# A change to a kernel

A Trainium2 kernel in raw Bass. Each change is traced through the code before it is run; then its result is given, and at the end why.

## The inputs

From the reference program:

~~~python
D_MODEL = 1024
BATCH = 1
SEQ = 512
DEPTH = 2
P_DIM = 256
D_FF = 2816
ML_HEADS = 4
ML_QK_DIM = 64
ML_V_DIM = 128
ML_CHUNK = 64
SW_Q_HEADS = 8
SW_KV_HEADS = 2
SW_HEAD_DIM = 64
WINDOW = 128
REL_BUCKETS = 32
REL_MAX_DIST = 128
EPS = 1e-6
ML_QK_W = ML_HEADS * ML_QK_DIM
ML_V_W = ML_HEADS * ML_V_DIM
SW_Q_W = SW_Q_HEADS * SW_HEAD_DIM
SW_KV_W = SW_KV_HEADS * SW_HEAD_DIM
SPLITS = (ML_QK_W, ML_QK_W, ML_V_W, ML_V_W, ML_HEADS, ML_HEADS, SW_Q_W, SW_KV_W, SW_KV_W, D_MODEL, D_MODEL)
D_IN = 2 * ML_QK_W + 2 * ML_V_W + 2 * ML_HEADS + SW_Q_W + 2 * SW_KV_W + 2 * D_MODEL
CHUNK = 128
D_MIX = D_MODEL
GMLP_HEADS = 4
GMLP_HEAD_DIM = 64
GMLP_W = GMLP_HEADS * GMLP_HEAD_DIM
SSD_HEADS = 6
SSD_HEAD_DIM = 64
SSD_W = SSD_HEADS * SSD_HEAD_DIM
SSD_GROUPS = 2
SSD_STATE = 64
SSD_CONV = 4
SSD_XBC = SSD_W + 2 * SSD_GROUPS * SSD_STATE
MLA_HEADS = 6
MLA_NOPE = 64
MLA_ROPE = 32
MLA_V = 64
MLA_W = MLA_HEADS * MLA_V
MLA_Q_RANK = 384
MLA_KV_RANK = 256
ROPE_BASE = 10000.0
def setup_inputs(seed=0):
    out = dict(first_inputs(seed))
    for name, value in second_inputs(seed + 1).items():
        if name != "x":
            out[name + "_2"] = value
    return out
def setup_inputs(seed=0):
    import zlib
    import numpy as np
    out = dict(_drawn_inputs(seed))
    spreads = {}
    factors = {'b_igate': 64.0,
     'q_norm': 6.9,
     'k_norm': 5.016,
     'sinks': 8.0,
     'ple_norm': 3.348,
     'norm_mix_g_2': 3.145,
     'gmlp_v_norm_g_2': 8.0,
     'gmlp_b_s_2': 8.0,
     'ssd_conv_b_2': 3.773,
     'ssd_norm_g_2': 18.49,
     'mla_q_norm_g_2': 8.0,
     'mla_kv_norm_g_2': 8.0,
     'norm_mlp_g_2': 2.956,
     'final_norm_g_2': 7.833,
     'ssd_d_2': 8.0}
    for name, (base, spread) in spreads.items():
        noise = np.random.default_rng([zlib.crc32(name.encode()), seed]).standard_normal(out[name].shape)
        drawn = base * np.exp(spread * noise) if base else spread * noise
        out[name] = __import__('jax').numpy.asarray(drawn.astype(out[name].dtype))
    for name, factor in factors.items():
        out[name] = (out[name] * factor).astype(out[name].dtype)
    return out
~~~

## The kernel

This version passes the check below. Parts that the changes do not touch are left out, as marked.

~~~python
from contextlib import ExitStack
import concourse.bass as bass
from concourse import mybir
F32 = mybir.dt.float32
F32R = mybir.dt.float32r
BF16 = mybir.dt.bfloat16
ALU = mybir.AluOpType
ACT = mybir.ActivationFunctionType
AX = mybir.AxisListType
P = 128
S = 512
D = 1024
KT = D // P
NT = S // P
EPS = 1e-6
NEG = -1e30
# ... lines 17 to 19 left out
SW_H = 8
# ... lines 21 to 50 left out
R_FFN1, R_MIX, R_FFN2, R_PLE, R_MLOUT, R_QN, R_KN, R1 = 0, 8, 16, 24, 32, 36, 37, 38
Q_MIX, Q_MLP, Q_CQ, Q_CKV, Q_SSD, Q_GV, Q_CB, Q_CW, R2 = 0, 8, 16, 19, 21, 24, 26, 31, 51
# ... lines 53 to 56 left out
TOEP = 384
TOEP_REP = P // SW_H
# ... lines 59 to 70 left out
def program(nc, a):
    ctx = ExitStack()
    with ctx:
# ... lines 74 to 82 left out
        def sem(name):
            return ctx.enter_context(nc.semaphore(name))
        p2 = place("p2", [P, 2 * R2 + KT])
        small = place("small", [P, 64])
        g_first = small[:, 48:48 + KT]
# ... lines 88 to 92 left out
        p1 = place("p1", [P, 2 * R1])
        assert cursor[0] <= 9 * 2048, cursor[0]
        cursor[0] = 9 * 2048
        x_sb = place("x_sb", [P, KT, S])
# ... lines 97 to 101 left out
        tmp_all = place("tmp_all", [P, 4, S])
        tmp = [tmp_all[:, n, :] for n in range(4)]
# ... lines 104 to 106 left out
        acc = place("acc", [P, S])
        var = place("var", [P, S])
        const = place("const", [P, CONSTS])
        ones = place("ones", [P, P])
# ... lines 111 to 132 left out
        x_tok = at_kb("x_tok", 0, [P, NT, D])
        rows1 = at_kb("rows1", 16, [R1, 2, P])
        rows2 = at_kb("rows2", 17, [R2, 2, P])
        rows3 = at_kb("rows3", 18, [KT, P])
        onehot = at_kb("onehot", 19, [33, TOEP])
        rel = at_kb("rel", 21, [33, SW_H])
        rel_wide = at_kb("rel_wide", 22, [33, SW_H, TOEP_REP])
        toep = place("toep", [P, TOEP], offset=bias_at)
# ... lines 141 to 193 left out
        mask_qs = const[:, C_MQS:C_MQS + P]
        mask_sq = const[:, C_MSQ:C_MSQ + P]
        tri_st = const[:, C_TRI:C_TRI + P]
        bank = [ctx.enter_context(nc.psum_tensor(f"bank{n}", [P, S], F32)) for n in range(4)]
# ... lines 198 to 204 stand in the diff
            v_turned v_copied c_turned c_copied bc_ready bc_copied w_ready sc_ready p_ready pv_done abs_done
            head_done num_sq ml_ss ml_inv ml_rs ml_bc ml_bc_read mo_done ha_rounded ha_ready
            qk_squared qk_ss qk_inv qk_rs qk_bc qk_bc_read kk_copied
            lg_ready lg_read mx_ready ex_ready pn_ready pt_ready pt_copied o_ready o_done
            sig_done mixed_ready p_landed p_turned pt_split sg_done half_read ple_added kr_landed
# ... lines 210 to 221 left out
        def tiles_out(B, L, t, i=None, step=0):
            return at(L, B.tiles, B.base_tile + t + 1 + TILE_BANKS, i, step)
        def tiles_in(B, L, t, i=None, step=0):
# ... lines 225 to 231 left out
        def _(sp):
            def load(B, L, n, view, src, i=None, step=0):
                need = sp.lower_val(at(L, B.slabs, B.base_slab + n + 1, i, step))
                sp.dma_start(view(raw[n % RAW_SLOTS]), src).wait_op(s.split_done, need, "sem-ge")\
# ... lines 236 to 245 left out
            sp.dma_start(ident, a["const_pack"][:, C_IDENT:C_IDENT + P]).then_inc(s.setup_first, 16)
            for t in range(NT):
                sp.dma_start(x_tok[:, t, :], a["x"][0, t * P:(t + 1) * P, :]).then_inc(x_landed[t], 16)
# ... lines 249 to 265 left out
            with sp.Fori(0, 2) as L:
                ffn(L, a["ffn1_wi"], a["ffn1_wo"], S_FFN1)
                sp.wait_ge(s.toep_out, 16)
                need = sp.lower_val(tiles_out(Block1, L, T_FFN1 + 43))
                sp.dma_start(bias[:], bass.AP(scratch.tensor, P - 1, [[TOEP - 1, P], [P * TOEP, SW_H], [1, 2 * P]]))\
                  .wait_op(s.tile_evacuated, need, "sem-ge").then_inc(s.toep_in, 16)
# ... lines 272 to 278 left out
                sp.dma_start(sinks_now[:], a["sinks"][bass.ds(L, 1), :].to_broadcast([P, SW_H])).then_inc(s.small_landed, 16)
# ... lines 280 to 298 left out
            with sp.Fori(0, 2) as L:
# ... lines 300 to 303 left out
                for u, tile in enumerate(ORDER2):
                    if u == 4:
                        need = sp.lower_val(at(L, B.tiles, B.base_tile + TILE_BANKS))
                        sp.dma_start(ws_raw[:], a["gmlp_w_s_2"][bass.ds(L, 1)].rearrange("l h t s -> t (l h) s"))\
                          .wait_op(s.tile_evacuated, need, "sem-ge").then_inc(s.ws_landed, 16)
# ... lines 309 to 365 left out
        def _(gp):
            gp.memset(ones[:], 1.0).then_inc(s.consts_ready, 1)
            gp.drain()
            gp.memset(rel[32:33, :], 1.0)
            gp.sem_inc(s.split_done, RAW_SLOTS)
            gp.sem_inc(s.slab_used, AHEAD)
            gp.sem_inc(s.tile_evacuated, TILE_BANKS)
            gp.sem_inc(s.gate_split, 1)
            gp.wait_ge(s.setup_rel, 2 * 16)
            gp.drain()
            gp.tensor_copy(rel_wide[:], rel[:, :, None].to_broadcast([33, SW_H, TOEP_REP])).then_inc(s.consts_ready, 1)
            total = 2 * (B1_SLABS + B2_SLABS)
            with gp.Fori(0, total // SPLIT_SLOTS) as n:
                for j in range(SPLIT_SLOTS):
                    gp.wait_ge(s.hi_ready, n * SPLIT_SLOTS + j + 1)
                    for half in range(2):
# ... lines 382 to 388 stand in the diff
                pe.wait_ge(s.split_done, at(L, B.slabs, B.base_slab + n + 1 + RAW_SLOTS, i, step))
                return wh[n % SPLIT_SLOTS], wl[n % SPLIT_SLOTS]
            def open_tile(B, L, t, i=None, step=0):
                pe.wait_ge(s.tile_evacuated, at(L, B.tiles, B.base_tile + t + 1, i, step))
                return bank[(B.base_tile + t) % TILE_BANKS]
            def three(out, ah, al, bh, bl, first, last, new=False):
                one = pe.matmul(out, ah, bh, start=first, stop=False)
                if new:
                    one.then_inc(s.slab_used, 1)
                pe.matmul(out, ah, bl, start=False, stop=False)
                return pe.matmul(out, al, bh, start=False, stop=last)
            def unit(B, L, n, t, rh, rl, i=None, step=0, tstep=None, wait_k=None, width=P, kts=KT, c0=0, pitch=P,
                     new=True, inc=1, part_ready=s.xl_ready):
                tstep = step if tstep is None else tstep
                if new:
                    take_slab(B, L, n, i, step)
                out = open_tile(B, L, t, i, tstep)
                h, l = wh[n % SPLIT_SLOTS], wl[n % SPLIT_SLOTS]
                for k in range(kts):
# ... lines 408 to 411 left out
                    if new and k == 0:
                        first.then_inc(s.slab_used, 1)
# ... lines 414 to 417 left out
                last.then_inc(s.tile_ready, inc)
                return last
            def xl_wait(B, L, k):
                base = B.base_norm * KT
                return lambda kt: at(L, B.norms * KT, base + k * KT + kt + 1)
# ... lines 423 to 436 stand in the diff
                        for kt in range(4 * half, 4 * half + 4):
                            if u == 0:
                                pe.wait_ge(s.xl_ready, ready(kt))
                            c = kt * P
                            last = three(out, h[:, c:c + P], l[:, c:c + P], xh[:, kt, :], xl[:, kt, :], kt == 0,
                                         kt == KT - 1, new=kt == 4 * half and (u > 0) == (half > 0))
                        if half:
# ... lines 444 to 478 stand in the diff
                for half in range(2):
                    n0, t0 = n + 2 * FT + half * (FT // 2), t + 2 * FT + 4 * half
                    def down(q, i=None):
                        take_slab(Block1, L, n0 + q, i, 4)
# ... lines 483 to 485 left out
                        for kk_ in range(2):
                            kt = 2 * q + kk_ if i is None else i * 8 + (2 * q + kk_)
                            first, end = i is None and q == 0 and kk_ == 0, q == FT // 2 - 1 and kk_ == 1
                            for d in range(4):
                                if first:
                                    open_tile(Block1, L, t0 + d)
                                out = bank[(t0 + d) % TILE_BANKS][:]
# ... lines 493 to 495 left out
                                if end:
                                    last.then_inc(s.tile_ready, 1)
# ... lines 498 to 501 left out
                    for q in range(9, FT // 2):
                        down(q)
                        if k == 2 and half == 0 and q == 9:
                            pe.wait_ge(s.p_landed, at(L, 16, 16))
                            for c in range(2):
                                for m in range(NT):
                                    last = turn(mb[:, c, m * P:(m + 1) * P], p_tok[:, m, c * P:(c + 1) * P])
                            last.then_inc(s.p_turned, 1)
            def mlstm(L):
                pe.wait_ge(s.setup_const, 2 * 16)
# ... lines 512 to 522 left out
                pe.wait_ge(s.tile_evacuated, tiles_out(Block1, L, T_IN + 7))
# ... lines 524 to 537 left out
                def minus_m(pair):
# ... lines 539 to 547 left out
                    else:
                        pe.matmul(B4, sel4[:], var[0:ML_H, :], start=True, stop=True).then_inc(s.bc_ready, 1)
# ... lines 550 to 596 left out
            def gate_unit(L, g, half=None):
# ... lines 598 to 609 left out
                if half:
                    last.then_inc(s.tile_ready, 1)
# ... lines 612 to 875 left out
            def mla(L):
# ... lines 877 to 893 left out
                def values(part):
# ... lines 895 to 897 left out
                    for t in range(NT):
# ... lines 899 to 901 left out
                        for k in range(2):
                            c, tok = k * 192, slice(t * P, (t + 1) * P)
                            first = pe.matmul(out, ckh[:, k, tok], h[:, c:c + 192], start=k == 0, stop=False)
                            if t == 0 and k == 0:
                                first.then_inc(s.slab_used, 1)
                            pe.matmul(out, ckh[:, k, tok], l[:, c:c + 192], start=False, stop=False)
                            last = pe.matmul(out, ckl[:, k, tok], h[:, c:c + 192], start=False, stop=k == 1)
                        if part:
                            last.then_inc(s.tile_ready, 1)
# ... lines 911 to 913 left out
                pe.wait_ge(s.tile_evacuated, tiles_out(B, L, T2_KVB + 6))
# ... lines 915 to 971 left out
                for part in range(2):
                    if part:
                        pe.wait_ge(s.ao_done, at(L, 3, 3))
                    for u in range(4):
# ... lines 976 to 985 left out
                        if part:
                            last.then_inc(s.tile_ready, 1)
                        elif u == 0:
                            pair_turned(2)
            for L in range(2):
# ... lines 991 to 997 left out
                for half in range(2):
# ... lines 999 to 1004 left out
                    for dh in range(2):
                        n1, t1 = n0 + HALF2 + 8 * dh, t0 + HALF2 + 4 * dh
                        def down(q, i=None):
# ... lines 1008 to 1012 left out
                            for kk_ in range(2):
                                kt = 2 * q + kk_ if i is None else i * 8 + (2 * q + kk_)
                                first, end = i is None and q == 0 and kk_ == 0, q == 7 and kk_ == 1
                                for d in range(4):
# ... lines 1017 to 1022 left out
                                    if end:
                                        last.then_inc(s.tile_ready, 2 if half and dh and d == 3 else 1)
# ... lines 1025 to 1031 left out
            pe.wait_ge(s.tile_evacuated, tiles_out(Block2, 1, T2_MLP + 2 * (HALF2 + 8) - 1))
# ... lines 1033 to 1044 left out
        def _(act):
            def round_hi(B, L, n, i=None, step=0):
                act.wait_ge(raw_landed[n % RAW_SLOTS],
                            at(L, 8 * B.slabs, 8 * (B.base_slab + n - n % 2) + 16, i, 8 * step))
                act.wait_ge(s.slab_used, at(L, B.slabs, B.base_slab + n + 1, i, step))
                if B is Block2 and n == S2_IN + U_DT:
                    act.wait_ge(s.kr_landed, at(L, 3 * 16, 3 * 16))
                if B is Block2 and i is None and S2_QB <= n < S2_OUT:
                    beside = [5 if m < S2_KVB else 1 for m in range(S2_QB, S2_OUT)]
                    k = n - S2_QB
                    act.wait_ge(q_landed[n % RAW_SLOTS], at(L, 16 * sum(beside[k % 2::2]), 16 * sum(beside[k % 2:k + 1:2])))
                act.activation(wh[n % SPLIT_SLOTS][:], raw[n % RAW_SLOTS][:], ACT.Copy).then_inc(s.hi_ready, 1)
            def ahead(B, L, n, count, i=None, step=0):
                for k in range(count):
                    if n + k + AHEAD < B.slabs:
                        round_hi(B, L, n + k + AHEAD, i, step)
            def square_half(B, L, k, half):
                act.wait_ge(s.x_final, half_no(B, L, k, half))
                if half:
                    act.wait_ge(s.ss_ready, half_no(B, L, k, 0))
                act.activation(tmp_all[:], x_sb[:, 4 * half:4 * half + 4, :], ACT.Square).then_inc(s.sq_ready, 1)
            def norm(B, L, k, n):
                if k == 0 and n is not None:
                    ahead(B, L, n, 1)
                square_half(B, L, k, 1)
# ... lines 1070 to 1072 left out
                act.activation(rstd[:], var[:], ACT.Sqrt).then_inc(s.rstd_ready, 1)
                if n is not None:
                    ahead(B, L, n + 1, 3)
            def ffn(L, k, n, t, silu0):
                norm(Block1, L, k, n)
                def pair(f, i=None):
                    act.wait_ge(s.tile_evacuated, tiles_out(Block1, L, t + 2 * f, i, 4))
# ... lines 1080 to 1085 stand in the diff
                        pair(f, i)
                        round_hi(Block1, L, n + 2 * f + 1 + AHEAD, i, 4)
                n0 = n + 2 * FT
                with act.Fori(0, 3) as i:
                    ahead(Block1, L, n0, 4, i, 4)
                square_half(Block1, L, k + 1, 0)
# ... lines 1092 to 1094 left out
            def mlstm(L):
                act.wait_ge(s.tile_evacuated, tiles_out(Block1, L, T_IN + 11))
# ... lines 1097 to 1106 left out
                act.activation(var[0:ML_H, :], ml_rows[7][:], ACT.Exp, scale=-1.0).then_inc(s.emt_done, 1)
# ... lines 1108 to 1123 left out
                for pair in range(2):
# ... lines 1125 to 1128 left out
                    for h in range(2 * pair, 2 * pair + 2):
                        act.wait_ge(s.head_done, at(L, ML_H, h + 1))
                        act.activation(tmp[h][:], mb[:, 2 + h % 2, :], ACT.Square).then_inc(s.num_sq, 1)
# ... lines 1132 to 1134 left out
                act.activation(acc[:], B5, ACT.Abs).then_inc(s.abs_done, 1)
                ahead(Block1, L, S_GATE + 5, 1)
            def swa(L):
                act.wait_ge(s.tile_evacuated, tiles_out(Block1, L, T_IN + 17))
# ... lines 1139 to 1141 left out
                act.activation(acc[:], acc[:], ACT.Sqrt).then_inc(s.ml_rs, 1)
                act.wait_ge(s.qk_inv, at(L, 1, 1))
                act.activation(var[:], var[:], ACT.Sqrt)
                act.activation(tmp[3][0:32, :], tmp[3][0:32, :], ACT.Sqrt).then_inc(s.qk_rs, 1)
                act.wait_ge(s.ml_bc_read, at(L, ML_H, ML_H))
                act.activation(hah[:], num_sb[:], ACT.Copy).then_inc(s.ha_rounded, 1)
                gates(L, 0)
                for b in range(8):
# ... lines 1150 to 1155 left out
                    act.activation(small[:, 16:20], small[:, 8:12], ACT.Exp).then_inc(s.ex_ready, 1)
# ... lines 1157 to 1159 left out
            def gates(L, branch):
                act.wait_ge(s.tile_evacuated, tiles_out(Block1, L, T_GATE + 8 * branch + 7))
# ... lines 1162 to 1171 left out
            def ple(L):
                after, La = (Block1, 1) if L == 0 else (Block2, 0)
                square_half(Block1, L, 3, 1)
                ahead(Block1, L, S_PLE, 1)
                act.wait_ge(s.tile_evacuated, tiles_out(Block1, L, T_FFN2 + 51))
                act.wait_ge(s.tile_ready, tiles_in(Block1, L, T_PLE))
                act.activation(ple_sb[:], bank[T_PLE % TILE_BANKS][:], ACT.Copy).then_inc(s.tile_evacuated, 1)
                ahead(Block1, L, S_PLE + 1, 1)
                act.wait_ge(s.inv_var, norm_no(Block1, L, 3))
                act.activation(rstd[:], var[:], ACT.Sqrt).then_inc(s.rstd_ready, 1)
                for j in range(KT):
                    if j < 3:
                        ahead(Block1, L, S_PLE + 2 + j, 1)
                    elif 4 <= j < 4 + AHEAD:
                        round_hi(after, La, j - 4)
                    act.wait_ge(s.tile_evacuated, tiles_out(Block1, L, T_PLE + 1 + j))
                    act.activation(gate_sg[:, j, :], gate_sg[:, j, :], ACT.Sigmoid).then_inc(s.sg_done, 1)
                    if j == 3:
                        ahead(Block1, L, S_PLE + 5, 1)
                        square_half(Block1, L, Block1.norms, 0)
                        ahead(Block1, L, S_PLE + 6, 1)
            act.dma_start(rows1[R_FFN1:R_FFN1 + KT, :, :], a["ffn1_norm"].rearrange("l (r c) -> r l c", c=P))\
               .then_inc(s.setup_first, 16)
            act.dma_start(rel[0:32, :], a["rel_bias"]).then_inc(s.setup_rel, 16)
            act.dma_start(onehot[:], a["onehot"]).then_inc(s.setup_rel, 16)
            for dst, r0, n, name in ((rows1, R_MIX, 8, "mix_norm"),
                                     (rows1, R_FFN2, 8, "ffn2_norm"), (rows1, R_PLE, 8, "ple_norm"),
                                     (rows2, Q_MIX, 8, "norm_mix_g_2"), (rows2, Q_MLP, 8, "norm_mlp_g_2"),
                                     (rows2, Q_CQ, 3, "mla_q_norm_g_2"), (rows2, Q_CKV, 2, "mla_kv_norm_g_2"),
                                     (rows2, Q_SSD, 3, "ssd_norm_g_2"), (rows2, Q_GV, 2, "gmlp_v_norm_g_2"),
                                     (rows2, Q_CB, 5, "ssd_conv_b_2")):
                act.dma_start(dst[r0:r0 + n, :, :], a[name].rearrange("l (r c) -> r l c", c=P)).then_inc(s.setup_rows, 16)
            act.dma_start(rows1[R_MLOUT:R_MLOUT + ML_H, :, :], a["ml_out_norm"].rearrange("l h c -> h l c"))\
               .then_inc(s.setup_rows, 16)
            for r0, name in ((R_QN, "q_norm"), (R_KN, "k_norm")):
                for half in range(2):
                    act.dma_start(rows1[r0:r0 + 1, :, half * 64:half * 64 + 64], a[name].rearrange("(o l) c -> o l c", o=1))\
                       .then_inc(s.setup_rows, 16)
# ... lines 1210 to 1235 stand in the diff
                ahead(Block1, L, S_IN + 4, 8)
                mlstm(L)
                swa(L)
                gated(L)
                ffn(L, 2, S_FFN2, T_FFN2, FT)
                ple(L)
            def gmlp(L):
                for u in range(4):
                    act.wait_ge(s.tile_evacuated, tiles_out(Block2, L, T2_IN + u))
# ... lines 1245 to 1251 left out
                act.activation(tmp[1][:], tmp[0][:], ACT.Sqrt).then_inc(s.gv_rs, 1)
                ahead(Block2, L, S2_IN + 6, 4)
            def ssd(L):
# ... lines 1255 to 1258 left out
                act.activation(tmp[3][0:SSD_H, :], tmp[2][0:SSD_H, :], ACT.Abs)
                act.drain()
                act.activation(tmp[1][0:SSD_H, :], tmp[3][0:SSD_H, :], ACT.Exp, scale=-1.0)
                act.activation(small[0:SSD_H, 1:2], dt_now[:, 1:2], ACT.Exp)
                act.drain()
                act.activation(tmp[3][0:SSD_H, :], tmp[1][0:SSD_H, :], ACT.Ln, bias=1.0).then_inc(s.dt_log, 1)
# ... lines 1265 to 1277 left out
                def products(j):
                    c0 = 2 * P if j == 3 else 0
                    for g in range(2):
                        act.wait_ge(s.cb_ready, at(L, 8, 2 * j + g + 1 if j < 2 else 8))
                        act.activation(cb[g][j], mb[:, 2 + g, c0:c0 + S - j * P], ACT.Copy).then_inc(s.cb_copied, 1)
# ... lines 1283 to 1287 left out
                act.wait_ge(s.tile_evacuated, tiles_out(Block2, L, T2_IN + U_Z + 2))
# ... lines 1289 to 1291 left out
                for h in range(SSD_H):
                    if h < SSD_H - 1:
                        weights(h + 1)
                    if h == 3:
                        act.wait_ge(s.tile_evacuated, tiles_out(Block2, L, T2_IN + U_C + 4))
                        act.activation(c_sq[:], proj2[:, 13:18, :], ACT.Square).then_inc(s.c_squared, 1)
                    ahead(Block2, L, S2_IN + U_C + 1 + h, 1)
                    if h == 4:
                        act.wait_ge(s.c_inv, at(L, 1, 1))
                        act.activation(tmp[2][:], tmp[2][:], ACT.Sqrt).then_inc(s.c_rs, 1)
                act.wait_ge(s.c_bc, at(L, 1, 1))
                act.activation(var[:], B5, ACT.Copy).then_inc(s.c_scaled, 1)
            def mla(L):
# ... lines 1305 to 1311 left out
                act.activation(tmp[0][:], tmp[0][:], ACT.Sqrt).then_inc(s.y_rs, 1)
# ... lines 1313 to 1316 left out
                for t in range(NT):
                    n = T2_KVB + 3 + t
                    act.wait_ge(s.tile_ready, tiles_in(Block2, L, n))
                    act.activation(v_tok[:, t, :, 0:64],
                                   bank[(Block2.base_tile + n) % TILE_BANKS][:, 0:6 * 64].rearrange("p (h c) -> p h c", h=MLA_H),
                                   ACT.Copy, scale=small[:, 56 + t:57 + t]).then_inc(s.tile_evacuated, 1)
# ... lines 1323 to 1327 left out
                for c in range(NT * MLA_H):
# ... lines 1329 to 1333 left out
                    act.activation(prob[:, c % 4, 0:w], bank[c % TILE_BANKS][:, 0:w], ACT.Exp,
                                   bias=small[:, 32 + n:33 + n], scale=-1.0).then_inc(s.ae_ready, 1)
                    if c:
                        copied(c - 1)
                    if c == 10:
                        act.wait_ge(s.y_scaled, at(L, 1, 1))
                        act.activation(xh[:, 2:5, :], tmp_all[:, 1:4, :], ACT.Copy).then_inc(s.y_rounded, 1)
# ... lines 1341 to 1343 left out
            for L in range(2):
# ... lines 1345 to 1359 left out
                square_half(B, L, B.norms, 0)
                ahead(B, L, B2_SLABS - 6, 6)
            last_gain = lambda j: p2[:, 2 * R2 + j:2 * R2 + j + 1]
            for j in range(4):
                act.activation(y_sb[0][:, j, :], x_sb[:, j, :], ACT.Copy, scale=last_gain(j)).then_inc(s.fin_y, 1)
            act.wait_ge(s.ss_ready, half_no(Last, None, 0, 0))
            for j in range(4, KT):
                act.wait_ge(s.tile_evacuated, tiles_out(Block2, 1, T2_MLP + 2 * (HALF2 + 8) - KT + j))
                act.activation(tmp[j - 4][:], x_sb[:, j, :], ACT.Square).then_inc(s.fin_squared, 1)
                act.activation(y_sb[1][:, j - 4, :], x_sb[:, j, :], ACT.Copy, scale=last_gain(j)).then_inc(s.fin_y, 1)
            act.wait_ge(s.inv_var, norm_no(Last, None, 0))
            act.activation(small[:, 4:8], small[:, 0:4], ACT.Sqrt)
            act.drain().then_inc(s.rstd_ready, 1)
            for t in range(NT):
                act.wait_ge(s.fin_turned, NT + t + 1)
                act.activation(out_tok[:, t, S:2 * S], bank[t][:], ACT.Copy, scale=small[:, 4 + t:5 + t]).then_inc(s.fin_scaled, 1)
        @block.vector
        def _(dve):
# ... lines 1378 to 1381 left out
            def invert(out, sums, scale):
                dve.tensor_scalar(out, sums, scale, EPS, ALU.mult, ALU.add)
                dve.drain()
                return dve.reciprocal(out, out)
            def read_tile(B, L, t, out, scale, i=None, step=0, rows=(0, P), inc=1):
                dve.wait_ge(s.tile_ready, tiles_in(B, L, t, i, step))
                r0, r1 = rows
                return dve.tensor_tensor(out, bank[(B.base_tile + t) % TILE_BANKS][r0:r1, :], scale[r0:r1, :], ALU.mult)\
                          .then_inc(s.tile_evacuated, inc)
            def split_rows(rows, n, sign):
                hi, lo = rows_hl[64:64 + n, :], rows_hl[96:96 + n, :]
                dve.tensor_scalar(hi, rows, sign, None, ALU.mult)
# ... lines 1394 to 1401 stand in the diff
                                         in1=xh[:, j, :].bitcast(F32), op0=ALU.mult, op1=ALU.subtract)\
# ... lines 1403 to 1409 stand in the diff
                last.then_inc(s.ss_ready, 1)
            def first_half(B, L, k, g):
                dve.drain().then_inc(s.x_final, 1)
                if g is not None:
                    for j in range(4):
                        x_times_gain(j, g)
                sum_half(B, L, k, 0)
            def norm(B, L, k, g):
                dve.drain().then_inc(s.x_final, 1)
                if g is not None:
                    for j in range(4, 6):
                        x_times_gain(j, g)
                sum_half(B, L, k, 1)
                if g is not None:
                    for j in range(6, KT):
                        x_times_gain(j, g)
                dve.wait_ge(s.ss_psum, norm_no(B, L, k))
                invert(var[:], B4, 1.0 / D).then_inc(s.inv_var, 1)
            def scaled_tile(B, L, k, t, out, i=None, step=0, rows=(0, P), inc=1):
                dve.wait_ge(s.rstd_ready, norm_no(B, L, k))
                return read_tile(B, L, t, out, rstd, i, step, rows, inc)
            def add_x(B, L, t, j, scale=1.0, inc=1):
                dve.wait_ge(s.tile_ready, tiles_in(B, L, t))
                dve.scalar_tensor_tensor(out=x_sb[:, j, :], in0=bank[(B.base_tile + t) % TILE_BANKS][:], scalar=scale,
                                         in1=x_sb[:, j, :], op0=ALU.mult, op1=ALU.add).then_inc(s.tile_evacuated, inc)
# ... lines 1435 to 1452 stand in the diff
                    scaled_tile(Block1, L, k, t + 2 * f + 1, us[:], i, 4)
                    dve.drain()
                    dve.wait_ge(s.silu_done, at(L, 2 * FT, silu0 + f + 1, i, 2))
                    dve.tensor_tensor(us[:], us[:], gs[:], ALU.mult)
                    dve.drain()
# ... lines 1458 to 1471 left out
            def mlstm(L):
                fp, ig, e1, e2, fc, cc, mm, mt, lf = ml_rows
                if L == 0:
                    dve.wait_ge(s.setup_const, 2 * 16)
# ... lines 1476 to 1478 left out
                dve.tensor_tensor(ig[:], B4[0:ML_H, :], rstd[0:ML_H, :], ALU.mult)
                dve.tensor_tensor(fp[:], B4[32:32 + ML_H, :], rstd[32:32 + ML_H, :], ALU.mult)
                dve.drain()
                dve.tensor_scalar(ig[:], ig[:], b_gate_now[:, 0:1], None, ALU.add)
                dve.tensor_scalar(fp[:], fp[:], b_gate_now[:, 1:2], None, ALU.add).then_inc(s.gate_pre, 1)
# ... lines 1484 to 1500 left out
                dve.tensor_tensor(mt[:], mm[:], fc[:], ALU.add).then_inc(s.ml_rows_done, 1)
# ... lines 1502 to 1506 left out
                dve.tensor_copy(c_col[:].rearrange("p t h -> p (t h)"), B5[:, 0:NT * ML_H]).then_inc(s.c_copied, 1)
                more_in(L, 15)
                def minus_m(h):
                    dve.wait_ge(s.bc_ready, at(L, ML_H + 1, h + 1))
                    row = mb[:, h % 2, :].rearrange("p (t q) -> p t q", t=NT)
                    dve.tensor_tensor(neg_md[h % 2][:].rearrange("p (t q) -> p t q", t=NT), row,
                                      mask_sq[:, None, :].to_broadcast([P, NT, P]), ALU.add).then_inc(s.bc_copied, 1)
# ... lines 1514 to 1555 left out
                dve.reciprocal(acc[:], acc[:]).then_inc(s.ml_inv, 1)
# ... lines 1557 to 1563 left out
            def swa(L):
# ... lines 1565 to 1569 left out
                dve.reciprocal(tmp[3][0:32, :], tmp[3][0:32, :]).then_inc(s.qk_inv, 1)
# ... lines 1571 to 1608 left out
                for b in range(8):
# ... lines 1610 to 1622 left out
                    if b == 0:
                        dve.wait_ge(s.v_turned, at(L, 5, 5))
                        dve.tensor_copy(sv_tok[:].rearrange("p t c -> p (t c)"), B6).then_inc(s.v_copied, 1)
# ... lines 1626 to 1764 left out
            def ssd(L):
# ... lines 1766 to 1789 left out
                dve.tensor_copy(dt_col[:].rearrange("p t h -> p (t h)"), B5[:, 64:64 + NT * SSD_H]).then_inc(s.dcol_copied, 1)
                dve.drain()
                def decays(h):
                    dve.wait_ge(s.abc_ready, at(L, SSD_H, h + 1))
                    dve.tensor_tensor(tmp[h % 2][:].rearrange("p (t q) -> p t q", t=NT),
                                      mb[:, h % 2, :].rearrange("p (t q) -> p t q", t=NT),
                                      mask_sq[:, None, :].to_broadcast([P, NT, P]), ALU.add).then_inc(s.abc_copied, 1)
# ... lines 1797 to 1809 left out
                for i in range(3):
                    if i == 2:
# ... lines 1812 to 1815 left out
                        dve.reciprocal(tmp[2][:], tmp[2][:]).then_inc(s.c_inv, 1)
# ... lines 1817 to 1843 left out
            def mla(L):
# ... lines 1845 to 1852 left out
                dve.tensor_tensor(k_rot[rows, :], k_rot[rows, :], swapped[0][rows, :], ALU.add).then_inc(s.rot_done, 1)
# ... lines 1854 to 1857 left out
                for i in range(3):
                    t = T2_KVB + i
                    src = bank[(B.base_tile + t) % TILE_BANKS]
                    dve.wait_ge(s.tile_ready, tiles_in(B, L, t))
                    dve.tensor_tensor(k96[0:64, 2 * i, :], src[0:64, :], var[0:64, :], ALU.mult)
                    dve.tensor_tensor(k96[0:64, 2 * i + 1, :], src[64:P, :], var[64:P, :], ALU.mult)\
                       .then_inc(s.tile_evacuated, 1)
# ... lines 1865 to 1868 left out
                dve.reciprocal(tmp[0][:], tmp[0][:]).then_inc(s.y_inv, 1)
# ... lines 1870 to 1886 left out
                def head_scaled(h):
# ... lines 1888 to 1892 left out
                    dve.tensor_tensor(o_tok[:, :, h * 64:h * 64 + 64], head[:, :, 0:64],
                                      share[:, :, None].to_broadcast([P, NT, 64]), ALU.mult).then_inc(s.ao_scaled, 1)
# ... lines 1895 to 1916 left out
            for L in range(2):
# ... lines 1918 to 1922 left out
                for j in range(KT):
                    add_x(B, L, T2_OUT + j, j)
                    if j == 3:
                        dve.drain().then_inc(s.x_final, 1)
                        sum_half(B, L, 1, 0)
                for j in range(4):
                    x_times_gain(j, p2[:, L * R2 + Q_MLP:L * R2 + Q_MLP + KT])
                norm(B, L, 1, p2[:, L * R2 + Q_MLP:L * R2 + Q_MLP + KT])
                for half in range(2):
                    t0 = T2_MLP + half * (HALF2 + 8)
                    with dve.Fori(0, HALF2 // 4) as i:
                        for f in range(4):
                            ta, tb = tmp[f % 2], tmp[2 + f % 2]
# ... lines 1936 to 1941 left out
                    for j in range(KT):
                        add_x(B, L, t0 + HALF2 + j, j, inc=2 if half and j == KT - 1 else 1)
                        if half and j == 3:
                            first_half(B, L, B.norms, None if L else p2[:, R2 + Q_MIX:R2 + Q_MIX + KT])
            def more_squares(j):
                dve.wait_ge(s.fin_squared, j - 3)
                last = dve.tensor_tensor(acc[:], acc[:], tmp[j - 4][:], ALU.add)
# ... lines 1949 to 1958 left out
            invert(small[:, 0:4], mb[:, 0, 0:4], 1.0 / D).then_inc(s.inv_var, 1)
            dve.wait_ge(s.rstd_ready, norm_no(Last, None, 0))
            for t in range(NT):
                dve.wait_ge(s.fin_turned, t + 1)
                src = mb[:, t, :] if t else out_tok[:, t, 0:S]
# ... lines 1964 to 1970 stand in the diff
    r = np.arange(P)
    pack[:, C_IDENT:C_IDENT + P] = np.eye(P)
    for half in range(2):
        pack[64 * half:64 * half + 64, C_SEL + half:C_SEL + 32:2] = 1.0
# ... lines 1975 to 1983 left out
    dist = 255 - np.arange(TOEP)
# ... lines 1985 to 1987 left out
    onehot = ((np.arange(32)[:, None] == bucket[None, :]) & inside[None, :]).astype(np.float32)
    onehot = np.concatenate([onehot, np.where(inside, 0.0, NEG).astype(np.float32)[None, :]])
    rope = np.ones((P, S), np.float32)
# ... lines 1991 to 1994 left out
    return {"const_pack": pack, "sel4": sel4, "onehot": onehot, "rope_pack": rope}
# ... lines 1996 to 2015 left out
~~~

## The check

Each version is built for the chip and then run in the instruction-level simulator with its race detector on. The run must end, and the outputs must be finite and agree with the reference within bounds. A version can fail by a data race, a semaphore race, a deadlock, NaN or inf, wrong values, a read of memory that it has not written, or a refusal by the build. The simulator fills memory that was never written with NaN and refuses most reads of bytes that still belong to an earlier tile.

## Change 1, to the kernel above

~~~diff
--- before.py
+++ after.py
@@ -198,7 +198,7 @@
         mb = ctx.enter_context(nc.psum_tensor("mb", [P, 4, S], F32))
         B4, B5, B6, B7 = (mb[:, n, :] for n in range(4))
         scratch = nc.dram_tensor("toeplitz_rows", [SW_H, P, TOEP], F32, kind="Internal").ap()
-        names = """split_done slab_used hi_ready tile_ready tile_evacuated setup_first setup_const setup_rows setup_rel
+        names = """split_done half_split slab_used hi_ready tile_ready tile_evacuated setup_first setup_const setup_rows setup_rel
             setup_read setup_t setup_copied rel_psum toep_row toep_out toep_in consts_ready
             x_final sq_ready ss_ready ss_psum inv_var rstd_ready xl_ready
             silu_done hidden_ready gate_landed gate_split gates_psum gate_pre log1p ml_rows_done rows_split emt_done
@@ -382,7 +382,7 @@
                         part = slice(half * (SLAB // 2), (half + 1) * (SLAB // 2))
                         last = gp.tensor_tensor(wl[j][:, part], raw[j % RAW_SLOTS][:, part], wh[j][:, part].bitcast(F32),
                                                 ALU.subtract)
-                    last.then_inc(s.split_done, 1)
+                        last.then_inc(s.split_done if half else s.half_split, 1)
         @block.tensor
         def _(pe):
             def take_slab(B, L, n, i=None, step=0):
@@ -423,14 +423,18 @@
             def sum_squares(B, L, k):
                 pe.wait_ge(s.ss_ready, half_no(B, L, k, 1))
                 pe.matmul(B4, ones[:], acc[:], start=True, stop=True).then_inc(s.ss_psum, 1)
-            def first_units(B, L, n, t, k, sum_early=False):
+            def first_units(B, L, n, t, k, sum_early=False, setup=False):
                 ready = xl_wait(B, L, k)
                 for half in range(2):
                     if half and not sum_early:
                         sum_squares(B, L, k)
                     for u in range(4):
+                        if setup and not half:
+                            pe.wait_ge(s.half_split, u + 1)
+                            pe.wait_ge(s.setup_copied, u + 1)
+                        elif setup or not half:
+                            take_slab(B, L, n + u)
                         if not half:
-                            take_slab(B, L, n + u)
                             open_tile(B, L, t + u)
                         out = bank[(B.base_tile + t + u) % TILE_BANKS][:]
                         h, l = wh[(n + u) % SPLIT_SLOTS], wl[(n + u) % SPLIT_SLOTS]
@@ -444,35 +448,42 @@
                             last.then_inc(s.tile_ready, 1)
                         elif sum_early and u == 1:
                             sum_squares(B, L, k)
+                        elif setup and u == 1:
+                            tables_turned()
             def picked(h):
                 return pick[64:96 + SSD_H, h:h + 1].to_broadcast([32 + SSD_H, P])
             def turn(out, in_, k=P):
                 if k == P:
                     return pe.transpose(out, in_, ident)
                 return pe.matmul(out, in_, const[0:k, C_IDENT:C_IDENT + k], start=True, stop=True)
-            x_banks = [b[:] for b in bank] + [B4, B5, B6, B7]
             pe.wait_ge(s.setup_first, 2 * 16)
             turn(B7[:, 0:KT], rows1[R_FFN1:R_FFN1 + KT, 0, :], KT).then_inc(s.setup_t, 1)
             for t in range(NT):
                 pe.wait_ge(x_landed[t], 16)
-                for j in range(KT):
-                    if t == 0 and j == KT - 1:
+                for j in range(4):
+                    if t == 0 and j == 3:
                         pe.wait_ge(s.setup_read, 1)
-                    last = turn(x_banks[j][:, t * P:(t + 1) * P], x_tok[:, t, j * P:(j + 1) * P])
-            last.then_inc(s.setup_t, 1)
-            pe.wait_ge(s.setup_rows, 16 * N_ROWS)
-            pe.wait_ge(s.setup_copied, X_ORDER.index(4) + 1)
-            for l in range(2):
-                turn(B4[:, l * R1:(l + 1) * R1], rows1[:, l, :], R1)
-                turn(B4[:, 2 * R1 + l * R2:2 * R1 + (l + 1) * R2], rows2[:, l, :], R2)
-            turn(B4[:, 2 * R1 + 2 * R2:2 * R1 + 2 * R2 + KT], rows3[:], KT).then_inc(s.setup_t, 1)
-            pe.wait_ge(s.consts_ready, 2)
-            pe.wait_ge(s.setup_copied, X_ORDER.index(5) + 1)
-            pe.matmul(B5[:, 0:TOEP], rel_wide[:].rearrange("k h r -> k (h r)"), onehot[:], start=True, stop=True)\
-              .then_inc(s.rel_psum, 1)
-            pe.wait_ge(s.setup_copied, 6)
+                    last = turn(mb[:, j, t * P:(t + 1) * P], x_tok[:, t, j * P:(j + 1) * P])
+                    if t == NT - 1:
+                        last.then_inc(s.setup_t, 1)
+            for j in range(4, KT):
+                for t in range(NT):
+                    last = turn(bank[j - 4][:, t * P:(t + 1) * P], x_tok[:, t, j * P:(j + 1) * P])
+                last.then_inc(s.setup_t, 1)
+            def tables_turned():
+                pe.wait_ge(s.setup_rows, 16 * N_ROWS)
+                pe.wait_ge(s.setup_copied, 5)
+                pe.wait_ge(s.xl_ready, 4)
+                for l in range(2):
+                    turn(B5[:, l * R1:(l + 1) * R1], rows1[:, l, :], R1)
+                    turn(B5[:, 2 * R1 + l * R2:2 * R1 + (l + 1) * R2], rows2[:, l, :], R2)
+                turn(B5[:, 2 * R1 + 2 * R2:2 * R1 + 2 * R2 + KT], rows3[:], KT).then_inc(s.setup_t, 1)
+                pe.wait_ge(s.setup_rel, 2 * 16)
+                pe.wait_ge(s.consts_ready, 2)
+                pe.matmul(B6[:, 0:TOEP], rel_wide[:].rearrange("k h r -> k (h r)"), onehot[:], start=True, stop=True)\
+                  .then_inc(s.rel_psum, 1)
             def ffn(L, k, n, t, wh_count):
-                first_units(Block1, L, n, t, k)
+                first_units(Block1, L, n, t, k, setup=L == 0 and k == 0)
                 with pe.Fori(1, FT // 2) as i:
                     for u in range(4):
                         unit(Block1, L, n + u, t + u, xh, xl, i, 4)
@@ -1080,6 +1091,10 @@
                     act.activation(tmp[f % 2][:], tmp[f % 2][:], ACT.Silu).then_inc(s.silu_done, 1)
                 pair(0)
                 pair(1)
+                if L == 0 and k == 0:
+                    act.wait_ge(s.toep_row, 1)
+                    act.dma_start(scratch.rearrange("h (r e) c -> (h r) e c", e=SW_H),
+                                  toep[:, None, :].to_broadcast([P, SW_H, TOEP])).then_inc(s.toep_out, 16)
                 with act.Fori(1, FT // 2) as i:
                     for f in range(2):
                         round_hi(Block1, L, n + 2 * f + AHEAD, i, 4)
@@ -1210,26 +1225,24 @@
             act.dma_start(rows2[Q_CW:Q_CW + 20, :, :], a["ssd_conv_w_2"].rearrange("l k (r c) -> (k r) l c", c=P))\
                .then_inc(s.setup_rows, 16)
             act.dma_start(rows3[:], a["final_norm_g_2"].rearrange("(r c) -> r c", c=P)).then_inc(s.setup_rows, 16)
+            act.wait_ge(s.consts_ready, 1)
+            act.activation(small[:, 0:1], ones[:, 0:1], ACT.Copy)
+            def copy_x(j):
+                act.wait_ge(s.setup_t, 6 + j - 4)
+                act.activation(x_sb[:, j, :], bank[j - 4][:], ACT.Copy).then_inc(s.setup_copied, 1)
+            copy_x(4)
+            round_hi(Block1, None, 0)
+            copy_x(5)
+            round_hi(Block1, None, 1)
+            copy_x(6)
+            copy_x(7)
+            act.wait_ge(s.setup_t, 5)
+            act.activation(x_sb[:, 0:4, :], mb[:], ACT.Copy).then_inc(s.setup_copied, 1)
+            act.drain().then_inc(s.x_final, 1)
+            square_half(Block1, None, 0, 0)
+            round_hi(Block1, None, 2)
             act.dma_start(const[:, P:CONSTS], a["const_pack"][:, P:CONSTS]).then_inc(s.setup_const, 16)
             act.dma_start(sel4[:], a["sel4"]).then_inc(s.setup_const, 16)
-            def copy_x(j):
-                act.activation(x_sb[:, j, :], x_banks[j], ACT.Copy).then_inc(s.setup_copied, 1)
-            x_banks = [b[:] for b in bank] + [B4, B5, B6, B7]
-            act.wait_ge(s.setup_t, 2)
-            for j in X_ORDER[0:3]:
-                copy_x(j)
-            round_hi(Block1, None, 0)
-            for j in X_ORDER[3:6]:
-                copy_x(j)
-            round_hi(Block1, None, 1)
-            for j in X_ORDER[6:8]:
-                copy_x(j)
-            round_hi(Block1, None, 2)
-            act.drain().then_inc(s.x_final, 1)
-            square_half(Block1, None, 0, 0)
-            act.wait_ge(s.toep_row, 1)
-            act.dma_start(scratch.rearrange("h (r e) c -> (h r) e c", e=SW_H), toep[:, None, :].to_broadcast([P, SW_H, TOEP]))\
-               .then_inc(s.toep_out, 16)
             for L in range(2):
                 ffn(L, 0, S_FFN1, T_FFN1, 0)
                 norm(Block1, L, 1, S_IN)
@@ -1394,8 +1407,8 @@
                 dve.drain()
                 dve.scalar_tensor_tensor(out=lo, in0=rows, scalar=sign, in1=hi.bitcast(F32), op0=ALU.mult, op1=ALU.subtract)\
                    .then_inc(s.rows_split, 1)
-            def x_times_gain(j, g):
-                x = x_sb[:, j, :]
+            def x_times_gain(j, g, source=x_sb):
+                x = source[:, j, :]
                 dve.tensor_scalar(xh[:, j, :], x, g[:, j:j + 1], None, ALU.mult)
                 dve.drain()
                 dve.scalar_tensor_tensor(out=xl[:, j, :], in0=x, scalar=g[:, j:j + 1],
@@ -1403,7 +1416,9 @@
                    .then_inc(s.xl_ready, 1)
             def sum_half(B, L, k, half):
                 dve.wait_ge(s.sq_ready, half_no(B, L, k, half))
-                last = dve.tensor_reduce((acc, var)[half][:], tmp_all[:].rearrange("p j t -> p t j"), AX.X, ALU.add)
+                dve.tensor_tensor(tmp_all[:, 0:2, :], tmp_all[:, 0:2, :], tmp_all[:, 2:4, :], ALU.add)
+                dve.drain()
+                last = dve.tensor_tensor((acc, var)[half][:], tmp[0][:], tmp[1][:], ALU.add)
                 if half:
                     dve.drain()
                     last = dve.tensor_tensor(acc[:], acc[:], var[:], ALU.add)
@@ -1435,18 +1450,21 @@
             dve.wait_ge(s.setup_t, 1)
             dve.tensor_copy(g_first, B7[:, 0:KT]).then_inc(s.setup_read, 1)
             for j in range(4):
-                dve.wait_ge(s.setup_copied, X_ORDER.index(j) + 1)
-                x_times_gain(j, g_first)
-            dve.wait_ge(s.setup_t, 3)
-            dve.tensor_copy(p1[:], B4[:, 0:2 * R1])
-            dve.tensor_copy(p2[:], B4[:, 2 * R1:2 * R1 + 2 * R2 + KT])
-            dve.wait_ge(s.rel_psum, 1)
-            dve.tensor_copy(toep[:], B5[:, 0:TOEP]).then_inc(s.toep_row, 1)
-            dve.drain()
-            dve.wait_ge(s.setup_copied, KT)
+                dve.wait_ge(s.setup_t, 2 + j)
+                x_times_gain(j, g_first, mb)
+            dve.wait_ge(s.setup_copied, 5)
             sum_half(Block1, None, 0, 0)
+            def tables_copied():
+                dve.wait_ge(s.setup_t, 10)
+                dve.tensor_copy(p1[:], B5[:, 0:2 * R1])
+                dve.tensor_copy(p2[:], B5[:, 2 * R1:2 * R1 + 2 * R2 + KT])
+                dve.wait_ge(s.rel_psum, 1)
+                dve.tensor_copy(toep[:], B6[:, 0:TOEP]).then_inc(s.toep_row, 1)
+                dve.drain()
             def ffn(L, k, g, g_next, t, silu0):
                 norm(Block1, L, k, g)
+                if L == 0 and k == 0:
+                    tables_copied()
                 def pair(f, i=None):
                     gs, us = tmp[f % 2], tmp[2 + f % 2]
                     scaled_tile(Block1, L, k, t + 2 * f, gs[:], i, 4)
@@ -1964,7 +1982,6 @@
                 dve.tensor_scalar(out_tok[:, t, 0:S], src, small[:, 4 + t:5 + t], None, ALU.mult).then_inc(s.fin_copied, 1)
 ML_OFF = [0, 512, 896, 1152]
 QK_ORDER = (4, 0, 1, 2, 3)
-X_ORDER = (0, 1, 4, 2, 5, 3, 6, 7)
 N_ROWS = 10 + 1 + 4 + 2
 def constants(np):
     pack = np.zeros((P, CONSTS), np.float32)
~~~

### Trace

1. Hunks in order.
- Names: adds semaphore `half_split`.
- GpSimd: each half of a slab now increments, `half_split` for half 0 and `split_done` for half 1.
- PE `first_units`: a `setup` form waits on `half_split` and `setup_copied`, and takes slabs in half 1.
- PE setup: x tiles 0..3 turn into `mb`, tiles 4..7 into `bank[0..3]`. The tables move to B5 and B6, inside `first_units`.
- ACT `ffn`: the `scratch` DMA moves after `pair(1)`.
- ACT setup: new copy order, one copy of all of `mb`, a write to `small[:, 0:1]`, and the const DMAs later.
- DVE: `x_times_gain` may read `mb`. `sum_half` becomes two adds. Tables are copied after the first `norm`.
- `X_ORDER` removed.

2. `setup_t` by hand. The gain turn gives 1. At t=3, j=0..3 give 2,3,4,5. The j=4..7 loop gives 6,7,8,9, and the tables give 10. DVE waits 1, then `2 + j` = 2..5, then 10. ACT waits `6 + j - 4` = 6..9, then 5. All increments come from PE matmuls, which the Trainium skill (TensorE page) says complete in program order, so no value is met by the wrong increment.

3. `setup_copied`: `copy_x(4..7)` gives 1..4 and the `mb` copy gives 5. In half 0, PE tile u writes `bank[u]`. Could it overwrite x tile 4+u? `pe.wait_ge(s.setup_copied, u + 1)` names exactly the copy of bank u. First u=0 waits 1, last u=3 waits 4. `open_tile` is met by the initial `TILE_BANKS`.

4. Bank B7 holds the gain turn. PE waits `setup_read` before t=0, j=3, the first x turn into `mb[:, 3]`. Does DVE's later read of `g_first` as a pointer scalar have an order after its own copy? DRAIN alone would not do, but the chain is copy, `setup_read`, PE wait, then `setup_t` 2 at t=3, DVE wait. That is a semaphore chain.

5. Slab halves. SLAB is the 1024 columns of kt 0..7, so half 0 reads `c` = 0..511, the part covered by GpSimd half 0. `half_split` reaches u+1 after slab u's first half; wh was complete because GpSimd waited `hi_ready`. In half 1 `elif setup or not half` calls `take_slab`, which waits `split_done` for each u. Non-setup calls keep `take_slab` in half 0 only. The second-half subtraction writes disjoint columns. `split_done` still fires on half 1, and each Q7 core finishes its share of half 0 first.

6. Could the new order lock? ACT's `round_hi` 0, 1, 2 need `slab_used` 1..3, supplied by `AHEAD` if that is 3. Slab 3 is rounded in `norm` and needs one PE increment, given at u=0, half 0, kt=0. That matmul needs `half_split` 1, `setup_copied` 1 and `xl_ready` 1, none depending on slab 3. `tables_turned` at u=1 waits for `setup_rows` (DMAs issued earlier by ACT), `setup_copied` 5, `xl_ready` 4, `setup_rel` and `consts_ready` 2. `setup_copied` 5 needs PE's setup turns, `consts_ready` 1, `slab_used` 1 and 2, and slabs 0 and 1 landed. DVE's `xl_ready` 4 needs only `setup_t` 5. PE u=2 needs slab 2, rounded after `square_half`, which waits only `x_final`. DVE waits `ss_psum`, which comes after half 0 and needs `ss_ready` for both halves; ACT's second square needs slab 3 and the first `ss_ready`. No cycle.

7. Tables into B5 and B6. Readers of those banks are ACT's `mb` copy (closed by `setup_copied` 5) and DVE gains 1 and 2 (closed by `xl_ready` 4). Width in B5 is 2*38 + 2*51 + 8 = 186 of 512. B6 takes 384 columns. B4 is written by `sum_squares` after both `ss_ready`, beyond all setup reads. DVE reads B5 and B6 after 10 and `rel_psum`, while PE works in banks 0..3.

8. `mb` now has two reading engines: DVE `x_times_gain(j, g_first, mb)` and ACT `act.activation(x_sb[:, 0:4, :], mb[:], ACT.Copy)`. What orders them? ACT waits only `setup_t` 5 and does not wait `xl_ready`; DVE waits only `setup_t`. Nothing orders them. Both only read, so bytes cannot go stale, and an access race needs a writer. The Trainium skill (PSUM page) says that ScalarE-read with VectorE-read in one bank and quadrant collides on silicon. Whether the simulator's detector counts two reads is not shown. By time, ACT reaches this after four copies of 512 and two roundings of 1024, while DVE runs eight passes of 512; overlap is possible. This stays open as the main risk.

9. `x_sb`: ACT writes all of it, drains, and increments `x_final`; DVE reads x_sb tiles 4..7 after `setup_copied` 5. The `x_final` increment by DVE in `norm` follows DVE's wait on `sq_ready`, so the two increments stay ordered.

10. `x_times_gain` from `mb`: one PSUM tensor input, with xh from SBUF in the second instruction. Legal. It now writes xh and xl while PE still reads `x_tok` tiles 4..7, and `round_hi` writes wh[0] while tiles 5..7 are unread. The base of `at_kb` is left out, so any overlap with xh, xl or wh cannot be judged. The passing version already wrote xl while the rows were live, which says nothing about `x_tok` itself.

11. `sum_half`: tmp_all 0:2 += 2:4, drain, then tmp[0] + tmp[1]. That is the same sum of four. After the sum of half 0, the next ACT write of `tmp_all` waits `ss_ready`, set by the last add. The in-place add has identical input and output addresses.

12. `tables_copied` follows `norm(..., g)`. Which gain the first call passes is left out. If it were p1, tiles 4..7 would read unwritten bytes; `g_first` covers eight columns and would serve. No printed line decides. The p1 gains of later norms are read after the copy.

13. `toep`: DVE writes it, `toep_row` 1, ACT issues the DMA, and SP waits `toep_out` before loading `bias`. ACT's `pair(0)` and `pair(1)` do not need it, and SP waits only after its ffn loads. The later const DMAs are still waited for through `setup_const` in `mlstm`. `small[:, 0:1]` reads ones after `consts_ready` 1, and nobody needs column 0 that early.

14. `setup=L == 0 and k == 0` on PE needs a Python L. PE's Block1 loop is left out; ACT's is `for L in range(2)`. All printed uses of `X_ORDER` and `x_banks` are gone.

15. Counts, banks and slab waits close. The riskiest new access is the shared read of `mb`; its later overwrite is closed by `setup_copied` 5 and `xl_ready` 4, and only a read-against-read bank rule would catch it. The forecast is a pass, with a data race next and an unwritten gain after it.

Verdict before the run: it passes the check (chance of passing: 66 in 100).

### Result

The version failed with a data race.

~~~text
PsumBankConflict: PSUM bank conflict (core 0): Activation READ(mb) and the earlier DVE READ(mb) both use PSUM bank 4, partitions 0-31, and nothing orders them: the earlier instruction is DVE instruction #3 and engine Activation is only synchronized with DVE instructions through #1.
Prior Instruction I-15927 : DVE TensorScalarPtr out=[dt.float32r@xl_59_set:[[4096, 128], [1, 512]]] in=[dt.float32@mb_set:[[2048, 128], [1, 512]], dt.float32@small_50_set+48:[[64, 128], [1, 1]], dt.float32@xh_58_set:[[4096, 128], [1, 512]]] op0=AluOpType.mult reverse0=False op1=AluOpType.subtract reverse1=False apply_transpose=False is_tensor_scalar_addr=False is_scalar_tensor_tensor=True is_tensor_tensor_scan=False negate_second_output=False  update:S[xl_ready]++1
Current Instruction I-13741 : ACT Activation wait:S[setup_t]>=5 out=[dt.float32@x_sb_57_set:[[4096, 128], [1, 2048]]] in=[dt.float32@mb_set:[[2048, 128], [1, 2048]], 0, 1, 0] func=ActivationFunctionType.Copy  update:S[setup_copied]++1
~~~

## Trying a fix

Step 8 left this open: Activation I-13741 waits only `setup_t` 5, while DVE #3, the first gain's second read of `mb`, raises `xl_ready`. ACT knows DVE only through #1. Waiting for `xl_ready` 4 orders all four bank pairs and implies `setup_t` 5.

~~~diff
--- before.py
+++ after.py
@@ -1237,5 +1237,5 @@
             copy_x(6)
             copy_x(7)
-            act.wait_ge(s.setup_t, 5)
+            act.wait_ge(s.xl_ready, 4)
             act.activation(x_sb[:, 0:4, :], mb[:], ACT.Copy).then_inc(s.setup_copied, 1)
             act.drain().then_inc(s.x_final, 1)
~~~

The fourth `xl_ready` follows DVE's last setup read of `mb`, so the ACT copy meets no open reader. Those four gains wait only for `setup_t` 2 to 5 and need nothing later from ACT, so no cycle arises. Later `xl_ready` increments come from DVE in order. What remains is what the first fault may hide: the gain passed to the first `norm`, and the left-out placement of the setup rows. A pass is more likely than not. Chance of passing: 77 in 100.

The patched version passed the check.

The pass confirms that waiting for `xl_ready` 4 before the single `mb` copy cures the fault in the check; the patched version was not run on a chip. It gives up any overlap of that copy with the four gains. PE's own `xl_ready` 4 wait is now implied by `setup_copied` 5. The fourth `xl_ready` follows the last of the gains' reads of `mb`, not DVE's last setup read of it: `tables_copied` reads B5 and B6, which are banks of `mb`, later. Those reads are ordered after the ACT copy, because PE waits for `setup_copied` 5 before it turns the tables and DVE waits for `setup_t` 10 and `rel_psum`.

## Why change 1 failed

The deciding rule comes from the message and from the Trainium skill's PSUM page: two engines may not be in one bank and quadrant together, reads against reads included.

A chip can be harmed: that page measured ScalarE and VectorE reads colliding, with error 1004 and mostly wrong data, when they overlap. Whether they overlap here was not run.

Before the change, only ACT read the x tiles out of PSUM; DVE waited for `setup_copied` and read `x_sb`.

The trace in hindsight. The forecast was wrong at step 8. It wrote "Nothing orders them", and then excused it with "Both only read, so bytes cannot go stale, and an access race needs a writer". The next sentence cited the PSUM page, which reports such reads colliding. The printed check indeed does not show whether the detector counts two reads, but that gave no ground for settling the doubt in favour of a pass. Step 15 named the same risk and still put a pass first; its "Counts, banks and slab waits close" is false for the banks, since the pair of reads in step 8 had no order. The missing order was in print: no `xl_ready` wait on ACT before the copy, and only `setup_read` linking DVE back to PE.

The possible faults left open in step 10 (early writes of xh, xl and wh against `x_tok`) and step 12 (the gain passed to `norm`) concern code that the repair leaves alone, and the patched version passed the check.

To carry over. When a change makes a second engine read a PSUM bank directly, look for a semaphore chain between the two engines' accesses per bank and quadrant, even if both only read. A shared wait on the producer gives no order between the two readers.
